# A change to a kernel

A Trainium2 kernel in raw Bass. Each change is traced through the code before it is run; then its result is given, and at the end why.

## The inputs

From the reference program:

~~~python
D_MODEL = 1024
BATCH = 1
SEQ = 256
DEPTH = 1
N_MEM = 256
D_MIX = D_MODEL
HEAD_DIM = 64
NSA_HEADS = 8
NSA_KV_HEADS = 2
NSA_WIDTH = NSA_HEADS * HEAD_DIM
NSA_KV_WIDTH = NSA_KV_HEADS * HEAD_DIM
CONV_WIDTH = D_MIX - NSA_WIDTH
CONV_K = 3
CMP_LEN = 32
CMP_STRIDE = 16
CMP_HIDDEN = 256
SEL_LEN = 64
N_SEL = 16
WINDOW = 512
Q_BLK = 128
ROPE_THETA = 10000.0
XATTN_HEADS = 4
XATTN_HEAD_DIM = D_MODEL // XATTN_HEADS
N_EXPERTS = 32
TOP_K = 4
D_FF = D_MODEL
SWIGLU_LIMIT = 7.0
SWIGLU_ALPHA = 1.702
MOE_BLK = 128
RMS_EPS = 1e-5
NEG_INF = -1e30
FORCED = 1e30
IN_SIZES = (NSA_WIDTH, NSA_KV_WIDTH, NSA_KV_WIDTH, NSA_KV_WIDTH, NSA_KV_WIDTH, NSA_KV_WIDTH, NSA_KV_WIDTH, 3 * NSA_HEADS, CONV_WIDTH, CONV_WIDTH, CONV_WIDTH)
IN_COLS = NSA_WIDTH + 6 * NSA_KV_WIDTH + 3 * NSA_HEADS + 3 * CONV_WIDTH
kernel_name = 'hymba_nsa_shortconv_moe_block'
~~~

The reference program's inputs, by name, type and shape:

~~~text
x: float32 [1, 256, 1024]
mem: float32 [1, 256, 1024]
positions: int32 [1, 256]
g_mix_norm: float32 [1, 1024]
w_mix_in: float32 [1, 1024, 2840]
cmp_pos_k: float32 [1, 32, 64]
cmp_pos_v: float32 [1, 32, 64]
cmp_w1_k: float32 [1, 2048, 256]
cmp_b1_k: float32 [1, 256]
cmp_w2_k: float32 [1, 256, 64]
cmp_w1_v: float32 [1, 2048, 256]
cmp_b1_v: float32 [1, 256]
cmp_w2_v: float32 [1, 256, 64]
conv_w: float32 [1, 3, 512]
g_nsa_out: float32 [1, 512]
g_conv_out: float32 [1, 512]
w_mix_out: float32 [1, 1024, 1024]
g_xattn_norm: float32 [1, 1024]
g_mem_norm: float32 [1, 1024]
w_xq: float32 [1, 1024, 1024]
w_xkv: float32 [1, 1024, 2048]
w_xo: float32 [1, 1024, 1024]
g_moe_norm: float32 [1, 1024]
w_router: float32 [1, 1024, 32]
b_router: float32 [1, 32]
w_gate_up: float32 [1, 32, 1024, 2048]
b_gate_up: float32 [1, 32, 2048]
w_down: float32 [1, 32, 1024, 1024]
b_down: float32 [1, 32, 1024]
g_final: float32 [1024]
~~~

## The kernel

This version passes the check below. Parts that the changes do not touch are left out, as marked.

~~~python
import numpy as np
import concourse.bass as bass
from concourse import mybir
from contextlib import ExitStack
F32 = mybir.dt.float32
F32R = mybir.dt.float32r
BF16 = mybir.dt.bfloat16
I32 = mybir.dt.int32
ALU = mybir.AluOpType
ACT = mybir.ActivationFunctionType
AX = mybir.AxisListType.X
P = 128
BANK = 512
D = 1024
S = 256
T = S // P
# ... lines 17 to 26 left out
E = 32
# ... lines 28 to 42 left out
    def link(ins, sem=None):
        sem = default if sem is None else sem
        key = id(sem)
        count[key] = count.get(key, 0) + 1
        ins.then_inc(sem, 1)
        eng.wait_ge(sem, count[key])
    return link
def trunk(nc, x, mem, positions, g_mix_norm, w_mix_in, cmp_pos_k, cmp_pos_v, cmp_w1_k, cmp_b1_k,
# ... lines 51 to 54 left out
    with ctx:
# ... lines 56 to 71 left out
        A = sb("A", [P, 8192])
# ... lines 73 to 205 left out
        BW = 2 * FF + D
        b_raw = A[0:96, 0:BW]
        b_prt = A[0:96, 4096:4096 + BW // 2].bitcast(BF16)
# ... lines 209 to 248 left out
        ps = ctx.enter_context(nc.psum_tensor("ps", [P, 8 * BANK], F32))
        def bank(i, n=1):
# ... lines 251 to 262 left out
        ld_bias, ld_end, ld_gain = sem("ld_bias"), sem("ld_end"), sem("ld_gain")
# ... lines 264 to 267 left out
        act_part, pool_res = sem("act_part"), sem("pool_res")
# ... lines 269 to 275 left out
        dve_cnv, dve_kT = sem("dve_cnv"), sem("dve_kT")
# ... lines 277 to 289 left out
        pe_ss, act_sst, pe_mo, dve_h1 = sem("pe_ss"), sem("act_sst"), sem("pe_mo"), sem("dve_h1")
# ... lines 291 to 341 left out
        with nc.Block() as block:
            @block.sync
            def _(sp):
# ... lines 345 to 386 left out
                sp.wait_ge(pe_mo, 2 * T)
# ... lines 388 to 396 left out
                for n, (k, j) in enumerate(STREAM):
# ... lines 398 to 406 left out
                                            sp.wait_ge(g_freed, r * (E * FILLS) + e * FILLS + i + 1)
                                            fill(bass.ds(e, 1), i, spare_slot(i)).then_inc(g_arr[i % SPARE], 16)
                            sp.wait_ge(g_done, 1)
                    if n == 2:
                        sp.wait_ge(pe_two, TWO["q", 1])
                        for part in range(3):
                            sp.dma_start(b_raw[part * E:(part + 1) * E, 0:2 * FF], b_gate_up[0]).then_inc(ld_bias, 16)
                            sp.dma_start(b_raw[part * E:(part + 1) * E, 2 * FF:BW], b_down[0]).then_inc(ld_bias, 16)
                    if n == 4:
                        sp.wait_ge(pe_s2, T)
                    if n == 5:
                        sp.wait_ge(pe_two, TWO["oT", 1])
                    if n in (6, 7):
                        sp.wait_ge(pe_xo, n - 3)
                    if n == 8:
                        sp.wait_ge(act_part, 3)
                    if n == 9:
                        sp.wait_ge(pe_lg, T)
                    if n >= RING:
                        sp.wait_ge(freed, n - RING + 1)
                    if n == FILLS * E - 1:
                        f = (j - GU_FILLS) * 4 * P
                        halves = w_down[0, k:k + 1, f:f + 4 * P, :].rearrange("o (p h c) n -> p h (o c n)", h=2, c=2)
                        sp.dma_start(ring[ring_slot(k, j)][:, 0:2 * D], halves[:, 0]).then_inc(arrived[ring_slot(k, j)], 16)
                        sp.dma_start(ring[ring_slot(k, j)][:, 2 * D:4 * D], halves[:, 1]).then_inc(ld_last, 16)
                    else:
                        fill(slice(k, k + 1), j, ring_slot(k, j)).then_inc(arrived[ring_slot(k, j)], 16)
                sp.wait_ge(freed, FILLS * A_EXP + GU_FILLS + 2)
                sp.dma_start(gfin, g_final.rearrange("(a n) -> a n", a=1).to_broadcast([P, D])).then_inc(ld_end, 16)
                for t in range(T):
                    sp.wait_ge(f_out, t + 1)
                    sp.dma_start(out_v[:, t, :], H[:, t, :]).then_inc(st_out, 16)
                sp.wait_ge(st_out, 16 * T)
            @block.gpsimd
            def _(pool):
                link = links(pool, pool_seq)
                link(nc.gpsimd.memset(ident[:], 0.0))
                nc.gpsimd.affine_select(out=ident[:], in_=ident[:], compare_op=ALU.not_equal, fill=1.0, base=0,
                                        pattern=[[-1, P]], channel_multiplier=1).then_inc(pool_cst, 1)
                nc.gpsimd.memset(ones[:], 1.0).then_inc(pool_cst, 1)
                link(nc.gpsimd.memset(mask[:], 0.0))
                nc.gpsimd.affine_select(out=mask[:], in_=mask[:], compare_op=ALU.is_ge, fill=NEG, base=P,
                                        pattern=[[-1, S]], channel_multiplier=1).then_inc(pool_cst, 1)
                link(nc.gpsimd.memset(cmask[:], 0.0))
                nc.gpsimd.affine_select(out=cmask[:], in_=cmask[:], compare_op=ALU.is_ge, fill=NEG,
                                        base=-(CLEN - 1), pattern=[[P, T], [-CSTR, NCMP]],
                                        channel_multiplier=1).then_inc(pool_cst, 1)
                link(nc.gpsimd.memset(valid[:], 1.0))
                nc.gpsimd.affine_select(out=valid[:], in_=valid[:], compare_op=ALU.is_ge, fill=0.0,
                                        base=-(CLEN - 1), pattern=[[P, T]], channel_multiplier=1).then_inc(pool_cst, 1)
                def weight_low(i):
                    c = MIX_ORDER[i]
                    pool.wait_ge(act_whi, i + 1)
                    nc.gpsimd.tensor_tensor(wo_lo[:, c, :], w_out[:, c, :], wo_hi[:, c, :], ALU.subtract).then_inc(pool_wlo, 1)
                pool.wait_ge(pe_unit, UNITS_X)
                nc.gpsimd.memset(blkf, 0.0).then_inc(pool_cst, 1)
                nc.gpsimd.memset(Pcf, 0.0).then_inc(pool_cst, 1)
                i = 0
                for n in range(T * J):
# ... lines 466 to 471 stand in the diff
                for part in range(3):
                    link(nc.gpsimd.iota(bdiff[part * E:(part + 1) * E], pattern=[[0, SLOTS]], base=0, channel_multiplier=1,
                                        allow_small_or_imprecise_dtypes=True), pool_moe)
                link(nc.gpsimd.iota(lead, pattern=[[1, E]], base=0, channel_multiplier=0,
                                    allow_small_or_imprecise_dtypes=True), pool_moe)
                link(nc.gpsimd.memset(zer, 0.0), pool_moe)
                link(nc.gpsimd.iota(rank, pattern=[[1, SLOTS]], base=1, channel_multiplier=0,
                                    allow_small_or_imprecise_dtypes=True), pool_moe)
                link(nc.gpsimd.iota(koff, pattern=[[-SLOTS, ROUNDS]], base=-1, channel_multiplier=0,
                                    allow_small_or_imprecise_dtypes=True), pool_moe)
# ... lines 482 to 490 stand in the diff
                def root(t, src, junk):
                    link(nc.scalar.activation(junk, src, ACT.Square, accum_out=ss[:, t:t + 1]))
                    return nc.scalar.activation(rst[:, t:t + 1], ss[:, t:t + 1], ACT.Sqrt, bias=eps[:], scale=1.0 / D)
                act.dma_start(gm_rows[:], g_mix_norm[0].rearrange("(k n) -> k n", n=P)).then_inc(ld_gain, 16)
                act.wait_ge(dve_eps, 1)
                link(nc.scalar.activation(rst[:, 0:1], eps[:], ACT.Sqrt))
                def x_high(b):
                    if b == 0:
                        act.wait_ge(dve_prm, 1)
                    act.wait_ge(pe_xmT, b + 1)
                    for a in range(2):
                        c = 2 * b + a
                        nc.scalar.activation(x_hi[:, c, :], bank(3 + 4 * (b % 2))[:, a * S:(a + 1) * S], ACT.Copy,
                                             scale=gmx[:, c:c + 1]).then_inc(act_xhi, 1)
                def row_high(kc):
                    act.wait_ge(ld_row[ROW_GROUP[kc][0]], 16 * ROW_GROUP[kc][1])
                    if kc >= ROWB:
                        act.wait_ge(pe_rk, kc - ROWB + 1)
                    base, _, at = ROW_AT[kc]
                    for n, w in ((0, BANK), (1, BANK), (2, ROWC - 2 * BANK)):
                        nc.scalar.copy(row_hi[kc % ROWB][:, n * BANK:n * BANK + w], base[:, at + n * BANK:at + n * BANK + w]
                                       ).then_inc(act_rhi, 1)
                def unit_high(u):
                    q, kc = u // KC, u % KC
                    if q < 3:
                        act.wait_ge(ld_cnv[CNV_GROUP[kc][0]], 16 * CNV_GROUP[kc][1])
                    elif q < 5:
                        act.wait_ge(ld_xv, 16)
                    elif q < 7:
                        act.wait_ge(ld_xk, 16)
                    else:
                        act.wait_ge(ld_q2, 16)
                        act.wait_ge(pe_mo, T)
                    if 4 <= u < UNITS:
                        act.wait_ge(pe_unit, slot_free(u))
                    if u >= UNITS:
                        nc.scalar.activation(high(u), raw(u), ACT.Copy, scale=prm[:, R_XA + kc:R_XA + kc + 1]).then_inc(act_uhi, 1)
                    else:
                        nc.scalar.copy(high(u), raw(u)).then_inc(act_uhi, 1)
                x_high(0)
                row_high(0)
                x_high(1)
                row_high(1)
                x_high(2)
                row_high(2)
                x_high(3)
                row_high(3)
                for t in range(T):
                    act.wait_ge(ld_x[t], 16)
                    root(t, H[:, t, :], early_junk).then_inc(act_sqrt, 1)
                    row_high(4 + t)
                act.wait_ge(ld_mem, 32)
                for t in range(T):
                    root(2 + t, mem_raw[:, t, :], early_junk).then_inc(act_sqrt, 1)
                    row_high(6 + t)
                act.wait_ge(dve_rem, 1)
                nc.scalar.activation(trig[:].rearrange("p a t n -> p (a t n)"), rem[:].rearrange("p a t n -> p (a t n)"),
                                     ACT.Sin).then_inc(act_trig, 1)
                act.dma_start(b_rt[:], b_router.to_broadcast([P, E])).then_inc(ld_misc, 16)
# ... lines 550 to 554 left out
                def rows_out(t):
                    pr = bank(4 * t, 3)
                    nc.scalar.copy(kraw[:, t], pr[:, NSA:NSA + 768].rearrange("p (k n) -> p k n", k=3)[:, :, 0:P]).then_inc(act_rows, 1)
# ... lines 558 to 605 left out
                nc.scalar.copy(qT[:, 0:2, :].rearrange("p a n -> p (a n)"), bank(0)).then_inc(act_qkT, 1)
                nc.scalar.copy(qT[:, 2:4, :].rearrange("p a n -> p (a n)"), bank(4)).then_inc(act_qkT, 1)
                nc.scalar.copy(kT.rearrange("p a n -> p (a n)"), bank(2)).then_inc(act_qkT, 1)
# ... lines 609 to 631 left out
                def pt_out(n):
# ... lines 633 to 636 left out
                    for g in range(G):
                        nb = 2 * (t + 1)
                        nc.scalar.copy(PT[g][:, 0:nb, j, :], bank(4 + g)[:, 0:nb * P].rearrange("p (b n) -> p b n", b=nb)
                                       ).then_inc(act_pt, 1)
                def hidden_out():
                    act.wait_ge(pe_hid, 1)
                    nc.scalar.copy(hid, bank(3)[:, 0:CHID]).then_inc(act_hid, 1)
# ... lines 644 to 649 left out
                def cmp_out():
                    act.wait_ge(pe_hid, 5)
                    nc.scalar.copy(PTc, bank(3)).then_inc(act_ce, 1)
                def weight_high(i):
# ... lines 654 to 659 left out
                    nc.scalar.copy(wo_hi[:, c, :], w_out[:, c, :]).then_inc(act_whi, 1)
# ... lines 661 to 694 left out
                        kv_out(KV_AFTER[n] + 1)
                    for _ in MIX_AT.get(n, []):
                        weight_high(i)
                        i += 1
                act.wait_ge(pe_ss, 1)
                nc.scalar.activation(gsr[:, 0:2], bank(3)[:, 0:2], ACT.Sqrt, bias=eps[:], scale=1.0 / CONVW).then_inc(act_sst, 1)
                pt_out(T * J - 1)
                for u in range(UNITS, UNITS + 2):
                    unit_high(u)
                o_high(1)
                o_square(1)
                for u in range(UNITS + 2, UNITS + 4):
                    unit_high(u)
                act.wait_ge(pe_ss, 2)
                nc.scalar.activation(gsr[:, 2:4], bank(2)[:, 0:2], ACT.Sqrt, bias=eps[:], scale=1.0 / NSA).then_inc(act_sst, 1)
                def second(what, t, b, dst, scale=None):
                    act.wait_ge(pe_two, TWO[what, t])
                    nc.scalar.activation(dst, bank(b), ACT.Copy, scale=1.0 if scale is None else scale).then_inc(act_two, 1)
                def split_high(what, t, dst):
                    act.wait_ge(pe_two, TWO[what, t])
                    for h in range(2):
                        nc.scalar.copy(dst[:, 4 * h:4 * h + 4, :], bank(4 * t + h).rearrange("p (c n) -> p c n", c=4)).then_inc(act_sp, 1)
                def second_gain(what, t, row):
                    act.wait_ge(pe_two, TWO[what, t])
                    for c in range(4, KC):
                        ins = nc.scalar.activation(XT[:, c, t * P:(t + 1) * P], bank(4 * t + 1)[:, (c - 4) * P:(c - 3) * P],
                                                   ACT.Copy, scale=prm[:, row + c:row + c + 1])
                    ins.then_inc(act_two, 1)
                def last_half(x, t):
                    return x[:, t, 4:8, :].rearrange("p c n -> p (c n)")
                for u in range(UNITS + 4, UNITS + 8):
                    unit_high(u)
                for t in range(T):
                    act.wait_ge(dve_h1, T + t + 1)
                    root(t, H[:, t, :], sq_junk[t]).then_inc(act_rt, 1)
                    split_high("h1T", t, h_hi[:, :, t * P:(t + 1) * P])
                    for u in range(*((UNITS + 8, UNITS + 14), (UNITS + 14, UNITS + 16))[t]):
                        unit_high(u)
                link(nc.scalar.activation(smx[:, 0, 0:1], eps[:], ACT.Exp))
                act.wait_ge(dve_rt, 1)
                second("q", 0, 3, XS[:, 0, BANK:D], rst[:, 0:1])
                second("qT", 0, 1, last_half(qT2, 0))
                act.wait_ge(dve_rt, 2)
                second("q", 1, 7, XS[:, 1, BANK:D], rst[:, 1:2])
                def exps2(t):
                    act.wait_ge(dve_m2, t + 1)
                    act.wait_ge(pe_two, TWO["qT", t])
                    for h in range(XH):
                        nc.scalar.activation(P2[:, t, h, :], bank(4 * t + 2, 2)[:, h * S:(h + 1) * S], ACT.Exp,
                                             bias=cnm[:, XH * t + h:XH * t + h + 1], scale=XD ** -0.5,
                                             accum_out=csm[:, XH * t + h:XH * t + h + 1]).then_inc(act_e2, 1)
                second("qT", 1, 5, last_half(qT2, 1))
                def pv_second(t):
                    act.wait_ge(pe_two, TWO["pv", t])
                    act.wait_ge(dve_sum2, t + 1)
                    for h in (2, 3):
                        ins = nc.scalar.activation(XS[:, t, h * XD:(h + 1) * XD], bank(4 * t + 3)[:, (h - 2) * XD:(h - 1) * XD],
                                                   ACT.Copy, scale=csm[:, XH * t + h:XH * t + h + 1])
                    ins.then_inc(act_two, 1)
# ... lines 754 to 764 stand in the diff
                    act.wait_ge(pool_res, 3 - n)
                    nc.scalar.copy(b_prt[0:n * E], b_raw[0:n * E]).then_inc(act_part, 1)
                for t in range(T):
                    act.wait_ge(dve_h2, 2 * t + 2)
                    act.wait_ge(pe_two, TWO["oT", t])
                    root(t, H[:, t, :], early_junk).then_inc(act_rt, 1)
                    if t == 0:
                        second_gain("h2T", t, R_MOE)
                for t in range(T):
                    act.wait_ge(dve_ng, t + 1)
                    nc.scalar.activation(gex[:, t, :], lg[:, t, :], ACT.Exp, bias=gneg[:, t:t + 1]).then_inc(act_gx, 1)
                act.wait_ge(m_gath, 1)
                nc.scalar.copy(hmf, bank(X_BANK)).then_inc(m_xr, 1)
                def expert(k):
                    act.wait_ge(m_gcl, k + 1)
                    nc.scalar.activation(sgm, gcl, ACT.Sigmoid, scale=ALPHA).then_inc(m_sg, 1)
                    if k + 1 < E:
                        act.wait_ge(m_gath, k + 2)
                        nc.scalar.copy(hmf, bank(X_BANK)).then_inc(m_xr, 1)
                    act.wait_ge(m_tr, k + 1)
                    nc.scalar.copy(hmf, bank(O_BANK)).then_inc(m_hT, 1)
                    act.wait_ge(freed, FILLS * (k + 1))
                    nc.scalar.copy(orow, bank(O_BANK)).then_inc(m_o, 1)
                for k in range(A_EXP):
                    expert(k)
                act.wait_ge(dve_flg, 1)
                more = act.value_load(flg[0:1, 1:2], min_val=0, max_val=1)
                with act.If(more > 0):
                    with act.Fori(0, ROUNDS - 1) as r:
                        on = act.value_load(flg[0:1, bass.ds(r + 1, 1)], min_val=0, max_val=1)
                        with act.If(on > 0):
                            with act.Fori(0, E) as e:
                                act.wait_ge(g_gath, r * (2 * E) + e * 2 + 1)
                                nc.scalar.copy(hmf, bank(X_BANK)).then_inc(g_sg, 1)
                                act.wait_ge(g_gcl, r * E + e + 1)
                                nc.scalar.activation(sgm, gcl, ACT.Sigmoid, scale=ALPHA).then_inc(g_sg, 1)
                                act.wait_ge(g_tr, r * E + e + 1)
                                nc.scalar.copy(hmf, bank(O_BANK)).then_inc(g_hT, 1)
                                act.wait_ge(g_freed, r * (E * FILLS) + e * FILLS + FILLS + SPARE)
                                nc.scalar.copy(orow, bank(O_BANK)).then_inc(g_o, 1)
                act.wait_ge(m_gcl, A_EXP + 1)
                nc.scalar.activation(sgm, gcl, ACT.Sigmoid, scale=ALPHA).then_inc(m_sg, 1)
                act.wait_ge(m_gath, B_EXP + 1)
                nc.scalar.copy(hmf, bank(X_BANK)).then_inc(m_xr, 1)
                act.wait_ge(m_tr, A_EXP + 1)
                nc.scalar.copy(hmf, bank(O_BANK)).then_inc(m_hT, 1)
                act.wait_ge(m_gcl, B_EXP + 1)
                nc.scalar.activation(sgm, gcl, ACT.Sigmoid, scale=ALPHA).then_inc(m_sg, 1)
                link(nc.scalar.activation(rst[:, 2:3], eps[:], ACT.Sqrt))
                act.wait_ge(m_tr, B_EXP + 1)
                nc.scalar.copy(sgm, bank(X_BANK)).then_inc(m_hT, 1)
                act.wait_ge(freed, DN_A)
                nc.scalar.copy(orow, bank(O_BANK)).then_inc(m_o, 1)
                act.wait_ge(freed, FILLS * E)
                nc.scalar.copy(orow_b, bank(U_BANK)).then_inc(m_o, 1)
                for t in range(T):
                    act.wait_ge(f_go, t + 1)
                    link(nc.scalar.activation(junk[t], bank(Y_BANK + 2 * t, 2), ACT.Square, accum_out=ss[:, t:t + 1]))
                    nc.scalar.activation(rst[:, t:t + 1], ss[:, t:t + 1], ACT.Sqrt, bias=eps[:], scale=1.0 / D
                                         ).then_inc(f_root, 1)
            @block.vector
            def _(dve):
# ... lines 827 to 831 left out
                def x_low(b):
                    for a in range(2):
                        c = 2 * b + a
                        dve.wait_ge(act_xhi, 2 * b + 2)
                        V.scalar_tensor_tensor(x_lo[:, c, :], bank(3 + 4 * (b % 2))[:, a * S:(a + 1) * S], gmx[:, c:c + 1],
                                               x_hi[:, c, :], ALU.mult, ALU.subtract).then_inc(dve_xlo, 1)
                def row_low(kc):
                    base, part, at = ROW_AT[kc]
                    for n, w in ((0, BANK), (1, BANK), (2, ROWC - 2 * BANK)):
                        dve.wait_ge(act_rhi, 3 * kc + n + 1)
                        V.tensor_tensor(part[:, at + n * BANK:at + n * BANK + w], base[:, at + n * BANK:at + n * BANK + w],
                                        row_hi[kc % ROWB][:, n * BANK:n * BANK + w], ALU.subtract).then_inc(dve_rlo, 1)
                def unit_low(u):
                    dve.wait_ge(act_uhi, u + 1)
                    if u >= UNITS:
                        V.scalar_tensor_tensor(low(u), raw(u), prm[:, R_XA + u % KC:R_XA + u % KC + 1], high(u),
                                               ALU.mult, ALU.subtract).then_inc(dve_ulo, 1)
                    else:
                        V.tensor_tensor(low(u), raw(u), high(u), ALU.subtract).then_inc(dve_ulo, 1)
# ... lines 851 to 866 left out
                link(V.tensor_scalar(turn[:], turn[:], big, None, ALU.subtract))
# ... lines 868 to 876 left out
                link(V.tensor_tensor(ang[:], ang[:], turn[:], ALU.subtract))
# ... lines 878 to 892 left out
                def rope(a1, a2, o1, o2, t, n, shape, sem_last):
# ... lines 894 to 901 left out
                    link(V.tensor_tensor(o1, tmp(ra), tmp(rb), ALU.subtract))
# ... lines 903 to 919 left out
                def mem_low(b):
                    for a in range(2):
                        c = 2 * b + a
                        dve.wait_ge(act_xhi, KC + 2 * b + 2)
                        V.scalar_tensor_tensor(m_lo[:, c, :], bank((0, 4, 2, 6)[b])[:, a * S:(a + 1) * S],
                                               prm[:, R_MEM + c:R_MEM + c + 1], m_hi[:, c, :], ALU.mult, ALU.subtract
# ... lines 926 to 959 left out
                def conv_low():
                    dve.wait_ge(act_cy, CC + 1)
                    for c in range(CC):
                        dve.wait_ge(act_thi, c + 1)
                        V.scalar_tensor_tensor(mix_lo[1][:, c, :], conv_y[:, c, :], prm[:, R_CNV + c:R_CNV + c + 1],
                                               mix_hi[1][:, c, :], ALU.mult, ALU.subtract).then_inc(dve_tlo, 1)
# ... lines 966 to 988 left out
                    dve.wait_ge(act_hs, 1)
                    link(V.tensor_scalar(hy, hy, 1.0, None, ALU.add))
                    link(V.reciprocal(hy, hy))
                    link(V.tensor_tensor(hTf, hx, hy, ALU.mult), dve_hT)
                def cmp_keys():
                    dve.wait_ge(pe_hid, 3)
                    link(V.tensor_copy(kcT[:], bank(7)[:, 128:128 + NCMP]), dve_ckv)
                    link(V.tensor_copy(vc[:], bank(7)[:, 256:256 + HD]), dve_ckv)
                def cmp_scores():
                    dve.wait_ge(pe_hid, 4)
                    dve.wait_ge(pool_cst, 7)
                    pc4 = Pc.rearrange("p (g t j) c -> p g t j c", g=G, t=T)
                    for g in range(G):
                        for t in range(T):
                            link(V.scalar_tensor_tensor(pc4[:, g, t], bank(3 + 4 * g)[:, 384 + t * 60:444 + t * 60].rearrange(
                                "p (j c) -> p j c", j=J), HD ** -0.5,
                                cmask[:, t, :].unsqueeze(1).to_broadcast([P, J, NCMP]), ALU.mult, ALU.add))
                    link(V.tensor_reduce(cnm[:], Pc, AX, ALU.max))
                    link(V.tensor_tensor(Pc, Pc, cnm[:].unsqueeze(2).to_broadcast([P, 16, NCMP]), ALU.subtract), dve_cx)
                def cmp_weigh():
                    dve.wait_ge(act_ce, 1)
                    link(V.tensor_reduce(csm[:], Pc, AX, ALU.add))
                    link(V.reciprocal(csm[:], csm[:]))
                    c4 = csm[:].rearrange("p (g t j) -> p g t j", g=G, t=T)
                    for t in range(T):
                        gt0 = gates[:, t, :].rearrange("p (g j b) -> p g j b", g=G, j=J)[:, :, :, 0]
                        link(V.scalar_tensor_tensor(c4[:, :, t, :], c4[:, :, t, :], valid[:, t:t + 1], gt0, ALU.mult, ALU.mult))
                    link(V.tensor_tensor(Pc, Pc, csm[:].unsqueeze(2).to_broadcast([P, 16, NCMP]), ALU.mult), dve_cp)
                def mask_max(n):
                    t, b = n // J, n % 2
                    nk = P * (t + 1)
                    dve.wait_ge(pe_sc, n + 1)
                    if n >= 2:
                        dve.wait_ge(pe_pt, n - 1)
                    mk = mask[:, S - nk:S].unsqueeze(1).to_broadcast([P, 4, nk])
                    sc = bank(0, 2).rearrange("p (a n) -> p a n", a=4)[:, :, 0:nk]
                    pb = Pb[:, b].rearrange("p g k n -> p (g k) n")[:, :, 0:nk]
                    link(V.scalar_tensor_tensor(pb, sc, HD ** -0.5, mk, ALU.mult, ALU.add), dve_sm)
                    link(V.tensor_reduce(nmx[:, b, :], pb, AX, ALU.max, negate=True), dve_sx)
                def weigh(n):
                    t, j, b = n // J, n % J, n % 2
                    nk = P * (t + 1)
                    dve.wait_ge(act_e, 4 * (n + 1))
                    link(V.reciprocal(cof[:, b, :], smx[:, b, :]))
                    gt2 = gates[:, t, :].rearrange("p (g j b) -> p g j b", g=G, j=J)[:, :, j, 1:3]
                    c2 = cof[:, b, :].rearrange("p (g k) -> p g k", g=G)
                    link(V.tensor_tensor(c2, c2, gt2, ALU.mult))
                    for g in range(G):
                        for k in range(2):
                            V.tensor_scalar(Pb[:, b, g, k, 0:nk], Pb[:, b, g, k, 0:nk], cof[:, b, 2 * g + k:2 * g + k + 1], None,
                                            ALU.mult).then_inc(dve_p, 1)
                def o_low(t):
                    o = bank(7 if t == 0 else 3).rearrange("p (j n) -> p j n", j=J)
                    for j in range(J):
                        dve.wait_ge(act_thi, CC + J * t + J)
                        V.scalar_tensor_tensor(mix_lo[0][:, j, t * P:(t + 1) * P], o[:, j, :], prm[:, R_NSA + j:R_NSA + j + 1],
                                               mix_hi[0][:, j, t * P:(t + 1) * P], ALU.mult, ALU.subtract).then_inc(dve_tlo, 1)
                def add_rows(t, banks, scale, done):
                    link(V.scalar_tensor_tensor(H[:, t, :], bank(banks[0], 2), scale, H[:, t, :], ALU.mult, ALU.add), done)
                def key_rows(b):
# ... lines 1049 to 1055 stand in the diff
                conv_gate(0)
                conv_gate(1)
                unit_low(UNITS_X + 4)
                blocks(0)
                dve.wait_ge(pool_cst, 5)
                mask_max(0)
                unit_low(UNITS_X + 5)
                unit_low(UNITS_X + 6)
                blocks(1)
                unit_low(UNITS_X + 7)
                unit_low(UNITS_X + 8)
                weigh(0)
                for u in range(UNITS_X + 9, UNITS_X + 7 + U_AT[0]):
                    unit_low(u)
                u = UNITS_X + 7 + U_AT[0]
                conv_low()
                dve.wait_ge(pool_cst, 1)
                V.memset(fold, 0.0).then_inc(dve_blk, 1)
                dve.wait_ge(dve_blk, 17)
                for v in range(2):
                    V.tensor_tensor(fold[:, v, 0:2 * NCMP], ident[:, 32 * v:32 * v + 2 * NCMP], ident[:, 64 + 32 * v:64 + 32 * v + 2 * NCMP],
                                    ALU.add).then_inc(dve_blk, 1)
                for n in range(1, T * J):
                    mask_max(n)
                    if n == 2:
                        hidden_gelu()
                        cmp_keys()
# ... lines 1083 to 1096 stand in the diff
                        if u < UNITS:
                            unit_low(u)
                        u += 1
                    if n == 4:
# ... lines 1101 to 1108 stand in the diff
                for u in range(UNITS + 2, UNITS + 4):
                    unit_low(u)
                dve.wait_ge(act_sst, 2)
                link(V.reciprocal(gsr[:, 2:4], gsr[:, 2:4]))
                def gain_rows(what, t, row, n):
                    dve.wait_ge(pe_two, TWO[what, t + n])
                    V.tensor_tensor(XT[:, 4 * n:4 * n + 4, t * P:(t + 1) * P], bank(4 * t + n).rearrange("p (c n) -> p c n", c=4),
                                    prm[:, row + 4 * n:row + 4 * n + 4].unsqueeze(2).to_broadcast([P, 4, P]), ALU.mult
                                    ).then_inc(dve_two, 1)
                def first(what, t, b, dst):
                    dve.wait_ge(pe_two, TWO[what, t])
                    V.tensor_copy(dst, bank(b)).then_inc(dve_two, 1)
                def reciprocal_root(t, i):
                    dve.wait_ge(act_rt, T * i + t + 1)
                    link(V.reciprocal(rst[:, t:t + 1], rst[:, t:t + 1]), dve_rt)
                def first_half(x, t):
                    return x[:, t, 0:4, :].rearrange("p c n -> p (c n)")
                def split_low(what, t, high, low):
                    for h in range(2):
                        dve.wait_ge(act_sp, SPLIT[what, t] + h + 1)
                        V.tensor_tensor(low[:, 4 * h:4 * h + 4, :], bank(4 * t + h).rearrange("p (c n) -> p c n", c=4),
                                        high[:, 4 * h:4 * h + 4, :], ALU.subtract).then_inc(dve_sp, 1)
                def q_rows(t):
                    dve.wait_ge(pe_two, TWO["q", t])
                    V.tensor_scalar(XS[:, t, 0:BANK], bank(4 * t + 2), rst[:, t:t + 1], None, ALU.mult).then_inc(dve_two, 1)
                def max2(t):
                    dve.wait_ge(pe_s2, t + 1)
                    c = slice(XH * t, XH * (t + 1))
                    link(V.tensor_reduce(cnm[:, c], bank(4 * t + 2, 2).rearrange("p (h n) -> p h n", h=XH), AX, ALU.max,
                                         negate=True))
                    link(V.tensor_scalar(cnm[:, c], cnm[:, c], XD ** -0.5, None, ALU.mult), dve_m2)
                for t in range(T):
                    dve.wait_ge(pe_mo, T + t + 1)
                    add_rows(t, MIX_BANKS[0][t], gsr[:, 2 + t:3 + t], dve_h1)
                    if t == 0:
                        for u in range(UNITS + 4, UNITS + 8):
                            unit_low(u)
                    if t == 1:
                        for u in range(UNITS + 12, UNITS + 14):
                            unit_low(u)
                    split_low("h1T", t, h_hi[:, :, t * P:(t + 1) * P], h_lo[:, :, t * P:(t + 1) * P])
                    reciprocal_root(t, 0)
                    for u in range(*((UNITS + 8, UNITS + 12), (UNITS + 14, UNITS + 16))[t]):
                        unit_low(u)
                q_rows(0)
                first("qT", 0, 0, first_half(qT2, 0))
                q_rows(1)
                first("qT", 1, 4, first_half(qT2, 1))
                max2(0)
                def pv_first(t):
                    dve.wait_ge(act_e2, XH * (t + 1))
                    c = slice(XH * t, XH * (t + 1))
                    link(V.reciprocal(csm[:, c], csm[:, c]), dve_sum2)
                    dve.wait_ge(pe_two, TWO["pv", t])
                    V.tensor_tensor(XS[:, t, 0:BANK].rearrange("p (h n) -> p h n", h=2),
                                    bank(4 * t + 2).rearrange("p (h n) -> p h n", h=2),
                                    csm[:, XH * t:XH * t + 2].unsqueeze(2).to_broadcast([P, 2, XD]), ALU.mult
                                    ).then_inc(dve_two, 1)
                first("pT", 0, 0, P2T[:, 0, 0:2].rearrange("p h m n -> p (h m n)"))
                max2(1)
# ... lines 1169 to 1329 left out
            def _(pe):
# ... lines 1331 to 1552 left out
                def mix_out(t, part, cols=(0, 1)):
                    high, low = mix_hi[part], mix_lo[part]
                    for n in cols:
                        for c in range(4):
                            for i, (a, w) in enumerate(((high, wo_hi), (high, wo_lo), (low, wo_hi))):
                                last = mm(bank(MIX_BANKS[part][t][n]), a[:, c, t * P:(t + 1) * P],
                                          w[:, 4 * part + c, n * BANK:(n + 1) * BANK],
                                          start=(c == 0 and i == 0), stop=(c == 3 and i == 2))
                    return last
                def key_transposes(blocks):
                    for b in blocks:
                        if b == 0:
                            pe.wait_ge(act_kv, 8)
                        if b >= 2:
                            pe.wait_ge(dve_kT, b - 1)
                        for a in range(2):
                            for t in range(T):
                                c = 2 * b + a
                                last = tr(bank((2, 6)[b % 2])[:, a * S + t * P:a * S + (t + 1) * P], k_rows[:, t, c * P:(c + 1) * P])
                        last.then_inc(pe_kT, 1)
                UNIT_WAIT = {UNITS_V: 4, UNITS_V + KC: 6}
                def units(n):
                    for u in range(UNITS_X + n[0], UNITS_X + n[1]):
                        if u in UNIT_WAIT:
                            pe.wait_ge(act_kv, UNIT_WAIT[u])
                        if u == UNITS_X + KC:
                            pe.wait_ge(dve_blk, 8)
                        unit(u)
                at = [0, U_FIRST]
                for n in range(T * J):
                    at.append(at[-1] + U_AT.get(n, 0))
                units((0, U_FIRST))
                scores(0)
                for n in range(T * J):
                    lo, hi = at[n + 1], at[n + 2]
                    if n == 0:
                        units((lo, hi))
                    if n == 1:
                        hidden()
                        units((lo, lo + 1))
                        hidden_transposes()
                        units((lo + 1, hi))
                    if n == 2:
                        units((lo, lo + 3))
                        cmp_kv()
                        units((lo + 3, hi))
                        cmp_scores()
                    if n == 3:
                        units((lo, hi))
                        cmp_p_transposes()
                    if n == 4:
                        units((lo, hi))
                        pv(0)
                    if n == 5:
                        conv_sums()
                        units((lo, hi))
                    if n == 6:
                        units((lo, hi))
                    if n == 7:
                        key_transposes((0, 1))
                        pe.wait_ge(dve_tlo, CC)
                        pe.wait_ge(act_osq, 1)
                        pe.wait_ge(pool_wlo, 4)
# ... lines 1616 to 1628 stand in the diff
                pe.wait_ge(pool_wlo, 8)
                pe.wait_ge(dve_h1, 1)
                mix_out(0, 0).then_inc(pe_mo, 1)
                o_sums()
                pe.wait_ge(dve_tlo, CC + 2 * J)
                mix_out(1, 0, (0,))
                def halves(t):
                    return bank(4 * t), bank(4 * t + 1)
                def eight_transposes(what, t, src):
                    for c in range(KC):
                        last = tr(bank(4 * t + c // 4)[:, (c % 4) * P:(c % 4 + 1) * P], src[:, c * P:(c + 1) * P])
                    last.then_inc(pe_two, 1)
                def ready(what, t):
                    pe.wait_ge(dve_two, EVICT[what, t])
                    pe.wait_ge(act_two, EVICT[what, t])
                def query_rows(t, n):
                    for c in range(KC):
                        u = UNITS + n * KC + c
                        if c % 4 == 0:
                            pe.wait_ge(dve_sp, SPLIT["h1T", t] + c // 4 + 1)
                        if t == 0:
                            pe.wait_ge(dve_ulo, u + 1)
                        last = split_mm(bank(4 * t + 2 + n), h_hi[:, c, t * P:(t + 1) * P], h_lo[:, c, t * P:(t + 1) * P],
                                        high(u), low(u), c)
                    return last
                def half_rows(t, n, lhs, w, chunks=range(KC)):
                    for c in chunks:
                        last = mm(bank(4 * t + 2 + n), lhs(c), w(c, n), start=(c == 0), stop=(c == KC - 1))
                    return last
                def wo(c, n):
                    return w_o2[:, n, c, :]
                def ot(t):
                    return lambda c: oT2[:, t, c, :]
                pe.wait_ge(dve_h1, T + 1)
                eight_transposes("h1T", 0, H[:, 0, :])
                mix_out(1, 0, (1,)).then_inc(pe_mo, 1)
                query_rows(0, 0)
                pe.wait_ge(dve_h1, T + 2)
                eight_transposes("h1T", 1, H[:, 1, :])
                query_rows(0, 1).then_inc(pe_two, 1)
                query_rows(1, 0)
                ready("q", 0)
                eight_transposes("qT", 0, XS[:, 0, :])
                query_rows(1, 1).then_inc(pe_two, 1)
                def scores2(t, heads):
                    ready("qT", t)
                    for h in heads:
                        for c in range(2):
                            last = mm(bank(4 * t + 2, 2)[:, h * S:(h + 1) * S], qT2[:, t, 2 * h + c, :], KT[:, 2 * h + c, :],
                                      start=(c == 0), stop=(c == 1))
                    return last
                scores2(0, (0, 1))
                ready("q", 1)
                eight_transposes("qT", 1, XS[:, 1, :])
                scores2(0, (2, 3)).then_inc(pe_s2, 1)
                scores2(1, range(XH)).then_inc(pe_s2, 1)
                def p2_transposes(t):
                    pe.wait_ge(act_e2, XH * (t + 1))
                    for h in range(XH):
                        for m in range(2):
                            c = 2 * h + m
                            last = tr(bank(4 * t + c // 4)[:, (c % 4) * P:(c % 4 + 1) * P], P2[:, t, h, m * P:(m + 1) * P])
                    last.then_inc(pe_two, 1)
                def pv2(t):
# ... lines 1693 to 1762 left out
                def bias(b, at, which):
                    for s in range(2):
                        last = mm(bank(b)[s * SLOTS:(s + 1) * SLOTS, :], which, b_prt[:, at + s * BANK:at + (s + 1) * BANK],
# ... lines 1766 to 1801 left out
                pe.wait_ge(act_part, 3)
# ... lines 1803 to 1940 left out
~~~

## The check

Each version is built for the chip and then run in the instruction-level simulator with its race detector on. The run must end, and the outputs must be finite and agree with the reference within bounds. A version can fail by a data race, a semaphore race, a deadlock, NaN or inf, wrong values, a read of memory that it has not written, or a refusal by the build. The simulator fills memory that was never written with NaN and refuses most reads of bytes that still belong to an earlier tile.

## Change 1, to the kernel above

~~~diff
--- before.py
+++ after.py
@@ -466,6 +466,10 @@
                     for _ in MIX_AT.get(n, []):
                         weight_low(i)
                         i += 1
+                def bias_rest(n):
+                    pool.wait_ge(act_part, 3 - n)
+                    link(nc.gpsimd.tensor_tensor(b_raw[0:n * E], b_raw[0:n * E], b_prt[0:n * E], ALU.subtract), pool_res)
+                bias_rest(2)
                 pool.wait_ge(pe_two, TWO["pv", 1])
                 link(nc.gpsimd.iota(iot.rearrange("p (s n) -> p s n", s=2), pattern=[[0, 2], [1, SLOTS]], base=0,
                                     channel_multiplier=0, allow_small_or_imprecise_dtypes=True), pool_moe)
@@ -482,9 +486,7 @@
                 link(nc.gpsimd.memset(tri, 0.0))
                 link(nc.gpsimd.affine_select(out=tri, in_=tri, compare_op=ALU.is_ge, fill=1.0, base=0,
                                              pattern=[[-1, P]], channel_multiplier=1), pool_moe)
-                for n in (2, 1):
-                    pool.wait_ge(act_part, 3 - n)
-                    link(nc.gpsimd.tensor_tensor(b_raw[0:n * E], b_raw[0:n * E], b_prt[0:n * E], ALU.subtract), pool_res)
+                bias_rest(1)
             @block.scalar
             def _(act):
                 link = links(act, act_seq)
@@ -754,11 +756,11 @@
                 exps2(0)
                 second("pT", 0, 1, P2T[:, 0, 2:4].rearrange("p h m n -> p (h m n)"))
                 exps2(1)
-                act.wait_ge(ld_bias, 16 * 6)
-                nc.scalar.copy(b_prt, b_raw).then_inc(act_part, 1)
                 pv_second(0)
                 second("pT", 1, 5, P2T[:, 1, 2:4].rearrange("p h m n -> p (h m n)"))
                 second("oT", 0, 1, last_half(oT2, 0))
+                act.wait_ge(ld_bias, 16 * 6)
+                nc.scalar.copy(b_prt, b_raw).then_inc(act_part, 1)
                 pv_second(1)
                 second("oT", 1, 5, last_half(oT2, 1))
                 for n in (2, 1):
@@ -1049,7 +1051,7 @@
                     dve.wait_ge(pe_kT, b + 1)
                     V.tensor_copy(KT[:, 2 * b:2 * b + 2, :].rearrange("p a n -> p (a n)"), bank((2, 6)[b % 2])).then_inc(dve_kT, 1)
                 def conv_rows(t):
-                    dve.wait_ge(pe_mo, t + 1)
+                    dve.wait_ge(pe_mo, T - t)
                     add_rows(t, MIX_BANKS[1][t], gsr[:, t:t + 1], dve_h1)
                 for u in range(UNITS_X, UNITS_X + 4):
                     unit_low(u)
@@ -1083,14 +1085,11 @@
                     if n == 3:
                         cmp_scores()
                     if n == 7:
-                        key_rows(0)
-                        key_rows(1)
+                        for b in range(4):
+                            key_rows(b)
                     weigh(n)
                     if n == 3:
                         cmp_weigh()
-                    if n == 7:
-                        key_rows(2)
-                        key_rows(3)
                     for i in range(U_AT.get(n, 0)):
                         if n == 1 and i == 1:
                             hidden()
@@ -1101,8 +1100,8 @@
                         o_low(0)
                 dve.wait_ge(act_sst, 1)
                 link(V.reciprocal(gsr[:, 0:2], gsr[:, 0:2]))
+                conv_rows(1)
                 conv_rows(0)
-                conv_rows(1)
                 for u in range(UNITS, UNITS + 2):
                     unit_low(u)
                 o_low(1)
@@ -1616,13 +1615,12 @@
                         mix_out(0, 1, (1,))
                         key_transposes((2, 3))
                         pe.wait_ge(dve_sm, T * J)
-                        mix_out(1, 1, (0,))
-                        pe.wait_ge(dve_kT, 4)
-                        mix_out(0, 1, (0,)).then_inc(pe_mo, 1)
+                        mix_out(1, 1).then_inc(pe_mo, 1)
                     if n + 1 < T * J:
                         scores(n + 1)
                     p_transposes(n)
-                mix_out(1, 1, (1,)).then_inc(pe_mo, 1)
+                pe.wait_ge(dve_kT, 4)
+                mix_out(0, 1, (0,)).then_inc(pe_mo, 1)
                 pe.wait_ge(act_sst, 1)
                 pv(1)
                 pe.wait_ge(dve_tlo, CC + J)
~~~

### Trace

**Step 1, the hunks in order.**
- Hunk 1, Pool: `bias_rest(n)` is defined, and `bias_rest(2)` moves ahead of `pool.wait_ge(pe_two, TWO["pv", 1])`. Touches `b_raw`, `b_prt`, `act_part`, `pool_res`.
- Hunk 2, Pool: the loop over (2, 1) becomes `bias_rest(1)` alone.
- Hunk 3, ACT: the `ld_bias` wait and the first `b_prt` copy move behind `second("oT", 0, ...)`.
- Hunk 4, DVE: `conv_rows(t)` waits `pe_mo` at T - t instead of t + 1.
- Hunk 5, DVE: all four `key_rows` now precede `weigh(7)`.
- Hunk 6, DVE: `conv_rows(1)` runs before `conv_rows(0)`, and both increment `dve_h1`.
- Hunk 7, PE: `mix_out(1, 1)` runs whole and gives `pe_mo` = 1. `mix_out(0, 1, (0,))` moves behind `p_transposes(7)` and gives `pe_mo` = 2, with the `dve_kT` 4 wait before it.

**Step 2, the bias chain.** Could the three partners wait in a circle? ACT copies 96 partitions, giving `act_part` = 1. Pool `bias_rest(2)` waits 3 - 2 = 1, subtracts 64 partitions and gives `pool_res` = 1. ACT with n = 2 waits 3 - 2 = 1 and copies 64 partitions, giving `act_part` = 2. Pool `bias_rest(1)` waits 2 and gives `pool_res` = 2. ACT with n = 1 waits 2 and gives `act_part` = 3. The numbers fit.

Pool now stalls on `act_part` 1 before its iotas, and ACT reaches that copy after `pe_two` passes `TWO["oT", 0]`. The printed Pool outputs after the stall are MoE constants counted by `pool_moe`; no printed attention instruction waits for them. SP at n == 2 loads `b_raw` after `TWO["q", 1]`, and its `act_part` 3 wait comes only at n == 8, so the load does not depend on the chain. The circle does not close in the printed lines.

**Step 3, bytes and legality of the bias work.** `b_raw` is A columns 0 to 3071 and `b_prt` begins at column 4096, so they are disjoint. The six DMAs are complete at `ld_bias` 96 before the copy. The Pool subtract is behind `act_part`, starts at partition 0 and touches SBUF only. The b_prt copy is later than before, hence no earlier against previous readers of A. Nothing is wrong here.

**Step 4, `key_rows` before `weigh(7)`.** Can DVE wait on transposes that PE withholds? PE at n = 7 issues `key_transposes((0, 1))`, then waits `dve_tlo` CC, `act_osq` 1 and `pool_wlo` 4. It then runs `mix_out(0, 1, (1,))` and `key_transposes((2, 3))`. Block 2 waits `dve_kT` 1 and block 3 waits `dve_kT` 2, met by `key_rows(0)` and `key_rows(1)`. DVE then passes `pe_kT` 3 and 4, gives `dve_kT` = 4, and runs `weigh(7)`.

`dve_sm` 8 comes from `mask_max(7)`, which is earlier on DVE. `p_transposes(7)` is after all of that and may use `weigh(7)`. ACT's `pt_out(7)` stands behind the loop. Whether Pool's first four `weight_low` calls sit behind `weigh(7)` depends on `MIX_AT`, which is left out; that point remains open and is not counted as a fault.

**Step 5, which PSUM banks `mix_out` for part 1 uses.** `MIX_BANKS` is left out, but `add_rows` reads `bank(banks[0], 2)`, so each entry is an adjacent pair.
- Scores use banks 0 and 1 (`bank(0, 2)` in `mask_max`), P transposes 4 and 5, keys 2 and 6, and o(0) uses 7. The conv sums and later o(1) use 3.
- Old `mix_out(1, 1, (0,))` stood right behind `dve_sm` 8, which frees 0 and 1. The pair for t = 1 is therefore (0, 1).
- Old `mix_out(0, 1, (0,))` stood behind `dve_kT` 4, which frees 2 and 6. The pair (2, 3) is excluded, because `pe.wait_ge(act_sst, 1)` and `pv(1)` claim bank 3 before any row eviction is awaited. The pair for t = 0 is therefore (6, 7).

New `mix_out(1, 1)` writes 0 and 1 after `dve_sm` 8, and new `mix_out(0, 1, (0,))` writes 6 after `dve_kT` 4. Both are covered.

**Step 6, `pe_mo`.** T = 2. `conv_rows(1)` waits 1, which now means t = 1 is complete. `conv_rows(0)` waits 2, which means t = 0 is complete. `pe_mo` is incremented on PE matmuls, which the Trainium skill (TensorE: Matmul & The Clock Gate) says complete in program order. ACT's `pe_mo` T and SP's `pe_mo` 2T keep their totals. This half of the swap is consistent.

**Step 7, `dve_h1`.** The same swap changes what the value 1 means. Before, `dve_h1` = 1 meant `conv_rows(0)` had read (6, 7). Now it means `conv_rows(1)` has read (0, 1). The consumer is unchanged: `pe.wait_ge(dve_h1, 1)`, then `mix_out(0, 0)`. Which banks does `mix_out(0, 0)` write?
- Pair (0, 1) would have collided with `conv_rows(1)` in the passing order, where value 1 did not cover it.
- Pair (2, 3) holds o(1) and sums.
- Pair (4, 5) would need no `dve_h1` wait, since `conv_rows` never reads it.
- Pair (6, 7) is exactly what the old value 1 released.

The best reading is `MIX_BANKS[0][0]` = (6, 7), with t = 1 in (4, 5). The latter fits `mix_out(1, 0, (1,))` running after transposes filled 0 and 1.

**Step 8, other waits that might close it.** PE after the loop passes `dve_kT` 4, `act_sst` 1, `dve_tlo` CC + J (`o_low(0)`, at DVE n = 4) and `pool_wlo` 8. None follows `conv_rows(0)`. `dve_tlo` CC + 2J follows it, but PE waits for that only after `mix_out(0, 0)`.

On the schedule, DVE finishes `conv_rows(1)` and `dve_h1` becomes 1. DVE then starts `conv_rows(0)`, reading 1024 columns of banks 6 and 7. PE may issue the first `mix_out(0, 0)` matmul into bank 6 at once. Nothing orders that write with the read. The PSUM page names a TensorE write and VectorE read on one bank and quadrant as `PSUM_COLLISION`, and the conv partial could also be overwritten. If the hidden pair were (4, 5) instead, `dve_tlo` CC + 2J would cover (6, 7) for t = 1.

**Step 9, later `dve_h1` users.** T + 1 and T + 2 come from the final `add_rows` in unchanged t order, after both `conv_rows`. H rows are updated only on DVE, with linked waits. These are sound.

**Step 10, weighing.** The bias chain and `pe_mo` hold. The unswapped `pe.wait_ge(dve_h1, 1)` most likely leaves `mix_out(0, 0)` unordered with `conv_rows(0)` on banks 6 and 7. The inference rests on a table that is left out. A deadlock through `pool_wlo` is a much weaker possibility. The forecast is a data race on those PSUM banks.

Verdict before the run: it fails with a data race (chance of passing: 27 in 100).

### Result

The version failed with a data race.

~~~text
PsumBankConflict: PSUM bank conflict (core 0): PE WRITE(ps) and the earlier DVE READ(ps) both use PSUM bank 6, partitions 0-31, and nothing orders them: the earlier instruction is DVE instruction #274 and engine PE is only synchronized with DVE instructions through #273.
Prior Instruction I-2111 : DVE TensorScalarPtr wait:S[pe_mo]>=2 out=[dt.float32@H_set:[[2048, 128], [1, 1024]]] in=[dt.float32@ps_set+3072:[[4096, 128], [1, 1024]], dt.float32@gsr_set:[[4, 128], [1, 1]], dt.float32@H_set:[[2048, 128], [1, 1024]]] op0=AluOpType.mult reverse0=False op1=AluOpType.add reverse1=False apply_transpose=False is_tensor_scalar_addr=False is_scalar_tensor_tensor=True is_tensor_tensor_scan=False negate_second_output=False  update:S[dve_h1]++1
Current Instruction I-4011 :  PE Matmult wait:S[dve_h1]>=1 out=[dt.float32@ps_set+3072:[[4096, 128], [1, 512]]] in=[dt.float32r@R_p_set+8192:[[24576, 128], [1, 512]], dt.float32r@XM_p_set+1024:[[4096, 128], [1, 128]]] start_tensor_calc=True stop_tensor_calc=False tile_size=(128, 128) tile_position=(0, 0) 
~~~

## Trying a fix

Steps 7 and 8 found this: I-2111 is `conv_rows(0)` (`pe_mo` >= 2), reading from `ps_set+3072`, bank 6. I-4011 opens `mix_out(0, 0)` there after `dve_h1` >= 1, now given by `conv_rows(1)`. PE needs the second increment, so the wait must be 2.

~~~diff
--- before.py
+++ after.py
@@ -1626,5 +1626,5 @@
                 pe.wait_ge(dve_tlo, CC + J)
                 pe.wait_ge(pool_wlo, 8)
-                pe.wait_ge(dve_h1, 1)
+                pe.wait_ge(dve_h1, 2)
                 mix_out(0, 0).then_inc(pe_mo, 1)
                 o_sums()
~~~

With 2, both `conv_rows` reads are over before `mix_out(0, 0)` writes. No circle arises: `conv_rows(0)` needs only `pe_mo` 2 and `act_sst` 1, which PE passes or gives earlier, and the third `dve_h1` increment needs `pe_mo` 3, given after this wait. The remaining risk is a later fault that this one hid, chiefly in the moved bias chain, whose surrounding DVE lines are partly left out. A pass is likely. Chance of passing: 88 in 100.

The patched version passed the check.

The run confirms that two `dve_h1` increments order `conv_rows(0)` before `mix_out(0, 0)`; it was not run on a chip. The patch cures the fault and keeps every hunk, giving up PE's start after one eviction. "must be 2" is too strong: evicting t = 0 first could keep the value 1. "needs only" omits earlier DVE queue waits, such as `act_e` 32 in `weigh(7)`. No hunk was tested alone.

## Why change 1 failed

The deciding rule is on the Trainium skill's PSUM page: a TensorE write and a VectorE read of one bank and quadrant must be ordered. Before the change, `conv_rows(0)` gave the first `dve_h1` increment, so PE's wait for 1 covered its read. The page says the hardware does not arbitrate: it raises `PSUM_COLLISION`, and colliding readers mostly get wrong data. A chip would be exposed to harm; not run.

The trace in hindsight. Steps 7 and 8 decided it. The message confirms banks 6 and 7 for the t = 0 read, which step 5 inferred with `MIX_BANKS` left out, and bank 6 for the write, which step 7 inferred. Step 7's (4, 5) for t = 1 of part 0 remains a guess, as does (0, 1) in step 5. Step 4 left open whether `pool_wlo` 4 can stall; the failing run reached the matmul after the `pool_wlo` 8 wait, and the patched version passes, so neither that nor the moved bias chain deadlocks.

To carry over. When two instructions that increment one semaphore are swapped, recheck what each count now proves at every wait on it, including waits outside the diff, and match it to the PSUM banks or SBUF bytes reused behind that wait.
